# A change to a kernel

A Trainium2 kernel in Tile. Each change is traced through the code before it is run; then its result is given, and at the end why.

## The inputs

From the reference program:

~~~python
D_MODEL = 1024
BATCH = 1
SEQ = 512
DEPTH = 2
GRID_W = 64
CTX_LEN = 256
N_MIXERS = 2
N_POOL_GROUPS = 4
POOL_WINDOWS = (2, 4, 8, 16)
POOL_GROUP_DIM = D_MODEL // N_POOL_GROUPS
HEAD_DIM = 128
N_Q_HEADS = D_MODEL // HEAD_DIM
N_KV_HEADS = 2
Q_PER_KV = N_Q_HEADS // N_KV_HEADS
QKV_DIM = (N_Q_HEADS + 2 * N_KV_HEADS) * HEAD_DIM
ROPE_THETA = 10000.0
Q_BLOCK = 128
D_FF = 4 * D_MODEL
N_MOD = 6
EPS = 1e-6
N_POOL_LAYERS = (DEPTH + 1) // 2
N_ATTN_LAYERS = DEPTH // 2
kernel_name = 'hybrid_pool_attn_dit_block'
_drawn_inputs = setup_inputs
def setup_inputs(seed: int = 0) -> dict:
    key = jax.random.key(seed)
    ks = jax.random.split(key, 20)
    f32 = jnp.float32
    nrm = lambda k, shape: jax.random.normal(k, shape, f32)
    gain = lambda k, shape: 1.0 + 0.05 * nrm(k, shape)
    return {
        'x': nrm(ks[0], (BATCH, SEQ, D_MODEL)),
        'c': nrm(ks[1], (BATCH, D_MODEL)),
        'ctx': nrm(ks[2], (BATCH, CTX_LEN, D_MODEL)),
        'c_ctx': nrm(ks[3], (D_MODEL,)),
        'w_ada': nrm(ks[4], (DEPTH, D_MODEL, N_MOD * D_MODEL)) * (0.5 * D_MODEL ** -0.5),
        'b_ada': 0.01 * nrm(ks[5], (DEPTH, N_MOD * D_MODEL)),
        'g_mix_pre': gain(ks[6], (DEPTH, D_MODEL)),
        'g_mix_post': gain(ks[7], (DEPTH, D_MODEL)),
        'g_mlp_pre': gain(ks[8], (DEPTH, D_MODEL)),
        'g_mlp_post': gain(ks[9], (DEPTH, D_MODEL)),
        'w_pool': nrm(ks[10], (N_POOL_LAYERS, N_POOL_GROUPS, POOL_GROUP_DIM, POOL_GROUP_DIM)) * POOL_GROUP_DIM ** -0.5,
        'pool_scale': 1.0 + 0.1 * nrm(ks[11], (N_POOL_LAYERS, D_MODEL)),
        'w_qkv': nrm(ks[12], (N_ATTN_LAYERS, D_MODEL, QKV_DIM)) * D_MODEL ** -0.5,
        'g_q': gain(ks[13], (N_ATTN_LAYERS, HEAD_DIM)),
        'g_k': gain(ks[14], (N_ATTN_LAYERS, HEAD_DIM)),
        'w_o': nrm(ks[15], (N_ATTN_LAYERS, D_MODEL, D_MODEL)) * D_MODEL ** -0.5,
        'w_mlp_in': nrm(ks[16], (DEPTH, D_MODEL, D_FF)) * D_MODEL ** -0.5,
        'w_mlp_out': nrm(ks[17], (DEPTH, D_FF, D_MODEL)) * D_FF ** -0.5,
    }
def setup_inputs(seed=0):
    import zlib
    import numpy as np
    out = dict(_drawn_inputs(seed))
    spreads = {}
    factors = {'g_mix_pre': 3.306, 'g_mix_post': 2.891, 'g_mlp_post': 2.846, 'g_q': 8.0, 'g_k': 8.0}
    for name, (base, spread) in spreads.items():
        noise = np.random.default_rng([zlib.crc32(name.encode()), seed]).standard_normal(out[name].shape)
        drawn = base * np.exp(spread * noise) if base else spread * noise
        out[name] = __import__('jax').numpy.asarray(drawn.astype(out[name].dtype))
    for name, factor in factors.items():
        out[name] = (out[name] * factor).astype(out[name].dtype)
    return out
~~~

## The kernel

This version passes the check below. Parts that the changes do not touch are left out, as marked.

~~~python
from contextlib import ExitStack
import numpy as np
import concourse.bass as bass
from concourse import mybir
from concourse._compat import with_exitstack
from concourse.masks import make_identity
F32 = mybir.dt.float32
F32R = mybir.dt.float32r
BF16 = mybir.dt.bfloat16
AF = mybir.ActivationFunctionType
ALU = mybir.AluOpType
AX = mybir.AxisListType
PSUM = bass.MemoryType.PSUM
P = 128
D = 1024
KT = D // P
LAT = 512
CTX = 256
TOK = LAT + CTX
NL = LAT // P
NT = TOK // P
# ... lines 22 to 27 left out
HALO = 8
BW = P + 2 * HALO
SEGS = ((0, LAT), (LAT, CTX))
SH1, SC1, GT1, SH2, SC2, GT2 = range(6)
TC_OPTS = dict(schedule_with_timeline_sim=True)
class Steps:
    def __init__(self):
        self.items = []
    def at(self, t, fn, *args):
        self.items.append((t, len(self.items), fn, args))
    def run(self):
        for _, _, fn, args in sorted(self.items, key=lambda z: z[:2]):
            fn(*args)
@with_exitstack
def backbone(ctx: ExitStack, tc, x, c, ctx_in, c_ctx, w_ada, b_ada, g_mix_pre, g_mix_post,
             g_mlp_pre, g_mlp_post, w_pool, pool_scale, w_qkv, g_q, g_k, w_o, w_mlp_in,
             w_mlp_out, rope, band, out):
    nc = tc.nc
    sy, ve, sc, gp, te = nc.sync, nc.vector, nc.scalar, nc.gpsimd, nc.tensor
    const = ctx.enter_context(tc.tile_pool(name="const", bufs=1))
# ... lines 48 to 52 left out
    def residents(stack):
        pool = stack.enter_context(tc.tile_pool(name="residents", bufs=1, side="right"))
        return (pool.tile([P, NT, D], F32, name="xr"), pool.tile([P, 2, D], F32, name="gate"),
                pool.tile([P, D], BF16, name="junk"))
    xr, gate, junk = residents(held[0])
    psA = ctx.enter_context(tc.tile_pool(name="psA", bufs=2, space=PSUM))
    psB = ctx.enter_context(tc.tile_pool(name="psB", bufs=4, space=PSUM))
    spill = ctx.enter_context(tc.tile_pool(name="spill", bufs=1, space=bass.MemoryType.DRAM)).tile([P, NT, D], F32, name="spill")
    acc = const.tile([P, NT * D], F32, name="acc")
# ... lines 62 to 64 left out
    cond = const.tile([P, KT, 32], F32, name="cond")
    sel = const.tile([P, 32], F32, name="sel")
    mods = [const.tile([P, 48, 2], F32, name=f"mods{i}") for i in range(2)]
    avec = [[const.tile([P, KT, 2], F32, name=f"avec{i}{s}") for s in range(2)] for i in range(2)]
    nhalf = const.tile([P, 4], F32, name="nhalf")
    grow = const.tile([P, 2, HD], F32, name="grow")
    ra = const.tile([P, 2 * KT * TOK], F32R, name="ra")
# ... lines 72 to 77 left out
    def open_units():
# ... lines 79 to 81 left out
        unit.extend(units[:, 4096 * i: 4096 * (i + 1)] for i in range(2))
    hH = ra[:, 0:KT * TOK].rearrange("p (k n) -> p k n", n=TOK)
    hL = ra[:, KT * TOK:].rearrange("p (k n) -> p k n", n=TOK)
    accv = acc.rearrange("p (t n) -> p t n", n=D)
    def raw_load(src, width, pool=None):
        t = (pool or pools[0]).tile([P, 2048], F32, tag="raw", name="raw")
        d = sy.dma_start(t.rearrange("p (a b) -> p a b", b=width), src)
        if pinned[0]:
            tc.keep_in_program_order(d)
        return t
    def work_tile():
        return tmp.tile([P, D], F32, tag="t", name="work")
    def sm_tile(tag):
        return small.tile([P, 8], F32, tag=tag, name=tag, bufs=2 if tag == "gc" else 8)
    def split_halves(raw, hi, lo):
        for q in range(2):
            z = slice(1024 * q, 1024 * q + 1024)
            sc.copy(hi[:, z], raw[:, z])
            ve.tensor_tensor(out=lo[:, z], in0=raw[:, z], in1=hi[:, z], op=ALU.subtract)
    def split(raw, hi, lo, pin=False, pool_hi=False, pool_lo=False, q=None):
        if q is not None:
            raw, hi, lo = (z[:, 512 * q:512 * q + 512] for z in (raw, hi, lo))
        a = gp.tensor_copy(hi, raw) if pool_hi else sc.copy(hi, raw)
        if pin:
            tc.keep_in_program_order(a)
        b = (gp if pool_lo else ve).tensor_tensor(out=lo, in0=raw, in1=hi, op=ALU.subtract)
        if pin:
            tc.keep_in_program_order(b)
    HALVES, THIRDS = ((0, 512), (512, 512)), ((0, 512), (512, 256), (768, 256))
    class Ring:
        def __init__(self, slots, halves=False):
            self.slots, self.n, self.halves = slots, 0, halves
        def load(self, src, width, pin=False, wait=None):
            raw = raw_load(src, width, rawp)
# ... lines 116 to 120 left out
            elif wait is None:
                split(raw, hi, lo, pin)
            else:
                wait.append((raw, hi, lo))
            f = lambda a: a.rearrange("p (k n) -> p k n", n=width)
            return f(hi), f(lo)
    def mean_square(src, ss, n):
        sc.activation(junk[:, 0:src.shape[-1]], src, AF.Square, scale=float(D) ** -0.5, accum_out=ss[:, n:n + 1])
        sc.activation(ss[:, n + 4:n + 5], ss[:, n:n + 1], AF.Identity, bias=ss[:, n + 3:n + 4] if n else eps)
    def rstd(ss, parts):
        r = sm_tile("rs")
        gp.tensor_tensor(out=r[:, 0:1], in0=ss[:, parts + 3:parts + 4], in1=nhalf[:, 0:1], op=ALU.pow)
        return r
    def row_rstd(src):
        ss = sm_tile("ss")
        mean_square(src, ss, 0)
        return rstd(ss, 1)
    make_identity(nc, ident)
    onesr = const.tile([P, 2], F32R, name="onesr")
    ve.memset(nhalf, -0.5)
# ... lines 141 to 146 stand in the diff
    row = lambda a: a.rearrange("l (r p) -> (l r) p", p=P)
    xt = x.rearrange("b (t p) d -> p (b t) d", p=P)
    ct = ctx_in.rearrange("b (t p) d -> p (b t) d", p=P)
    xload = lambda t: sy.dma_start(xr[:, t, :], xt[:, t, :] if t < NL else ct[:, t - NL, :])
# ... lines 151 to 166 stand in the diff
    pp = psB.tile([P, 512], F32, tag="b", name="pp")
    te.transpose(pp[:, 128:256], pr2, ident)
    te.transpose(pp[:, 0:128], pr1, ident)
    ve.tensor_reduce(out=sel, in_=ident.rearrange("p (j c) -> p c j", c=32), axis=AX.X, op=ALU.add)
    sc.activation(cond[:, :, 0:2].rearrange("p k c -> p c k"),
                  pp[:, 160:176].rearrange("p (c k) -> p c k", k=KT), AF.Silu)
    ve.tensor_copy(cols, pp[:, 0:128])
    ve.tensor_copy(gpc, pp[:, 128:160])
    parts, seeded, stale = {}, {}, [0]
    adaps = {}
    def ada_mm(i, m, c0, width, u):
        nk = 2048 // width
# ... lines 179 to 202 stand in the diff
                         in1=cols[:, i * 48 + at: i * 48 + at + w].unsqueeze(2).broadcast_to([P, w, nc_]),
                         op=ALU.add)
        if m in (SC1, SC2):
            s = 0 if m == SC1 else 1
            g0 = 96 + s * 16 + i * KT + 2 * j
            ve.scalar_tensor_tensor(out=avec[i][s][:, 2 * j:2 * j + w, 0:nc_], in0=mods[i][:, at:at + w, 0:nc_],
                                    scalar=1.0,
                                    in1=cols[:, g0:g0 + w].unsqueeze(2).broadcast_to([P, w, nc_]),
                                    op0=ALU.add, op1=ALU.mult)
    def ada_sum(i, m, j, nc_, part):
        raw = raw_load(w_ada[i, :, m * D + j * 256: m * D + (j + 1) * 256]
                       .rearrange("(k p) n -> p k n", p=P), 256).rearrange("p (k n) -> p k n", n=256)
        rows = []
        for c in range(nc_):
            r = small.tile([P, 256], F32, tag="rows", name="rows", bufs=3)
            z = ve.tensor_scalar(out=r, in0=raw[:, 0, :], scalar1=cond[:, 0, c:c + 1], scalar2=None, op0=ALU.mult)
            rows.append(r)
            tc.keep_in_program_order(z)
        for k in range(1, KT):
            for c, r in enumerate(rows):
                ve.scalar_tensor_tensor(out=r, in0=raw[:, k, :], scalar=cond[:, k, c:c + 1], in1=r,
                                        op0=ALU.mult, op1=ALU.add)
        for c, r in enumerate(rows):
            ve.transpose(raw[:, c, :], r)
        ve.tensor_reduce(out=part.rearrange("p (c g) -> p c g", c=nc_),
                         in_=raw[:, 0:nc_, :].rearrange("p c (g q) -> p c g q", q=32), axis=AX.X, op=ALU.add)
    def ada_fin(i, m, parts, nc_):
        n = 4 * nc_
        ps = psB.tile([P, 512], F32, tag="b", name="psada")
        stale[0] = 4
        for a in range(4):
            te.matmul(ps[32 * a:32 * a + 32, 0:2 * n], sel,
                      parts.rearrange("p (u c b a) -> p a u b c", c=nc_, b=2, a=4)[:, a], start=True, stop=True)
        ada_out(i, m, 0, ps[:, 0:2 * n], nc_, 8)
    def gate_cols(i, m, ci):
        gc = sm_tile("gc")
        g0 = (0 if m == GT1 else 16) + i * KT
        z = ve.tensor_tensor(out=gc, in0=mods[i][:, m * KT:(m + 1) * KT, ci], in1=gpc[:, g0:g0 + KT],
                         op=ALU.mult)
        if (i, m) == (1, GT2):
            tc.keep_in_program_order(z)
        return gc
    def gate_rows(i, m, ci):
        gc = gate_cols(i, m, ci)
        for h in range(2):
            ps = psB.tile([P, 512], F32, tag="b", name="psg")
            for k in range(4):
                te.matmul(ps[:, k * P:(k + 1) * P], gc[:, 4 * h + k:4 * h + k + 1].broadcast_to([P, P]), ident,
                          start=True, stop=True)
            sc.copy(gate[:, ci, 512 * h:512 * h + 512], ps)
    def gate_diag(i, m, ci, to=None):
        to = ci if to is None else to
        gc = gate_cols(i, m, ci)
        gh = small.tile([P, 2, KT], F32R, tag="gh", name="gh", bufs=2)
        ve.tensor_copy(gh[:, 0, :], gc)
        ve.tensor_tensor(out=gh[:, 1, :], in0=gc, in1=gh[:, 0, :], op=ALU.subtract)
        dg = [tmp.tile([P, KT, P], F32R, tag="t", name="diag") for _ in range(2)]
        for z, d in enumerate(dg):
            ve.tensor_tensor(out=d, in0=ident.unsqueeze(1).broadcast_to([P, KT, P]),
                             in1=gh[:, z, :].unsqueeze(2).broadcast_to([P, KT, P]), op=ALU.mult)
        for h in range(2):
            ps = psB.tile([P, 512], F32, tag="b", name="psg")
            for z, d in enumerate(dg):
                te.matmul(ps, onesr[:, 0:1].broadcast_to([P, P]), d[:, 4 * h:4 * h + 4, :], start=(z == 0), stop=(z == 1))
            sc.copy(gate[:, to, 512 * h:512 * h + 512], ps)
    slot = [0] * NL + [1] * (NT - NL)
    def gated(t, dst, src, n0, n1, pool=False):
        return (gp if pool else ve).tensor_tensor(out=dst[:, n0:n1], in0=src, in1=gate[:, slot[t], n0:n1], op=ALU.mult)
    def residual(t, y, n0=0, n1=D):
        ve.scalar_tensor_tensor(out=xr[:, t, n0:n1], in0=y[:, n0:n1], scalar=rs[t][:, 0:1],
                                in1=xr[:, t, n0:n1], op0=ALU.mult, op1=ALU.add)
    def scaled(dst, t, r):
        ve.tensor_scalar(out=dst, in0=xr[:, t, :], scalar1=r[:, 0:1], scalar2=None, op0=ALU.mult)
    def modulated_pair(t, i, s, hi, lo, works, wide, fine, on_act):
# ... lines 277 to 279 left out
        else:
            place, split2 = lambda z, ks: z[:, ks, slice(t * P, (t + 2) * P)], lambda z: z
        ci = 0 if t < NL else 1
        sh = (SH1, SH2)[s] * KT
        pss = []
        for q in range(4):
            if not wide:
                ps = psB.tile([P, 2, 256], F32, tag="b", name="psx")
            elif q % 2 == 0:
                both = psA.tile([P, 4, 256], F32, tag="a", name="psx")
            if wide:
                ps = both[:, 2 * (q % 2):2 * (q % 2) + 2, :]
            for kk in range(2):
                k = 2 * q + kk
                for u in range(2):
                    te.transpose(ps[:, kk, u * P:(u + 1) * P], works[u][:, k * P:(k + 1) * P], ident)
            pss.append(ps)
        for q in range(4):
            h = works[q // 2][:, 512 * (q % 2):512 * (q % 2) + 512].rearrange("p (k n) -> p k n", n=256)
            for kk in range(2):
                k = 2 * q + kk
                sa, b = avec[i][s][:, k, ci:ci + 1], mods[i][:, sh + k, ci:ci + 1]
                if not on_act[k]:
                    ve.tensor_scalar(out=h[:, kk, :], in0=pss[q][:, kk, :], scalar1=sa, scalar2=b,
                                     op0=ALU.mult, op1=ALU.add)
                else:
                    sc.activation(h[:, kk, :], pss[q][:, kk, :], AF.Identity, scale=sa, bias=b)
            if fine:
                ks = slice(2 * q, 2 * q + 2)
                sc.copy(place(hi, ks), split2(h))
                ve.tensor_tensor(out=place(lo, ks), in0=split2(h), in1=place(hi, ks), op=ALU.subtract)
            elif q % 2:
                ks = slice(2 * q - 2, 2 * q + 2)
                h = works[q // 2].rearrange("p (k n) -> p k n", n=256)
                sc.copy(place(hi, ks), split2(h))
                ve.tensor_tensor(out=place(lo, ks), in0=split2(h), in1=place(hi, ks), op=ALU.subtract)
    gflat = gate.rearrange("p a n -> p (a n)")
    bands = gflat[:, 0:12 * BW].rearrange("p (v g n) -> p v g n", v=3, g=4)
    edges = gflat[:, 12 * BW:12 * BW + 64].rearrange("p (v g n) -> p v g n", v=2, g=4)
    for v, c in ((0, HALO), (1, P)):
# ... lines 320 to 341 stand in the diff
    def rows_b(t):
        scaled(accv[:, t, :], t, rs[t])
    def centred(k):
        for ci, (t0, ln) in enumerate(SEGS):
            sa = avec[0][0][:, k, ci:ci + 1]
            d = accv[:, t0 // P:(t0 + ln) // P, k * P:(k + 1) * P]
            hi, lo = (z[:, k, t0:t0 + ln].rearrange("p (t n) -> p t n", n=P) for z in (hH, hL))
            sc.activation(hi, d, AF.Copy, scale=sa)
            ve.scalar_tensor_tensor(out=lo, in0=d, scalar=sa, in1=hi, op0=ALU.mult, op1=ALU.subtract)
    def clipped():
        w = work_tile()
        for ci, (t0, ln) in enumerate(SEGS):
            ends = lambda z: z[:, :, t0:t0 + ln].rearrange("p k (a n) -> p k a n", n=HALO)[:, :, 0:ln // HALO:ln // HALO - 1, :]
            h = w[:, 128 * ci:128 * ci + 128].rearrange("p (k v n) -> p k v n", k=KT, v=2)
            e = w[:, 256 + 128 * ci:384 + 128 * ci].rearrange("p (k v n) -> p k v n", k=KT, v=2)
            ve.tensor_tensor(out=e.rearrange("p k v n -> p k (v n)"), in0=wsum,
                             in1=mods[0][:, SH1 * KT:SH1 * KT + KT, ci:ci + 1].broadcast_to([P, KT, 2 * HALO]),
                             op=ALU.mult)
            ve.tensor_tensor(out=h, in0=ends(hH), in1=ends(hL), op=ALU.add)
            ve.tensor_tensor(out=h, in0=h, in1=e, op=ALU.add)
            ve.tensor_copy(ends(hH), h)
            ve.tensor_tensor(out=ends(hL), in0=h, in1=ends(hH), op=ALU.subtract)
    wpH, wpL = rb[:, 0:2048], rb[:, 2048:4096]
    wp3H = wpH.rearrange("p (k n) -> p k n", n=256)
    wp3L = wpL.rearrange("p (k n) -> p k n", n=256)
    pw = []
    def pool_weights():
# ... lines 369 to 378 stand in the diff
        pss = [pp_[:, 0, :], pp_[:, 1, :]]
        for g in range(4):
            seq = [(a, b, k) for k in (2 * g, 2 * g + 1) for a, b in ((hH, wp3H), (hH, wp3L), (hL, wp3H))]
            for n, (a, b, k) in enumerate(seq):
                te.matmul(pss[g // 2][:, (g % 2) * 256:(g % 2 + 1) * 256], a[:, k, sl], b[:, k, :],
                          start=(n == 0), stop=(n == len(seq) - 1))
        mix[t] = pp_
    def pool_ms(t):
        ss = sm_tile("ss")
        for q in range(2):
            mean_square(mix[t][:, q], ss, q)
        rs[t] = rstd(ss, 2)
    def pool_b(t):
        for q in range(2):
            gated(t, accv[:, t, :], mix[t][:, q], 512 * q, 512 * q + 512)
    def norm_r(t, half=False):
        y = yg.pop(t, accv[:, t, :])
        for h in range(2 if half else 1):
            residual(t, y, *((512 * h, 512 * h + 512) if half else (0, D)))
    def norm_s(t, half=False):
# ... lines 399 to 401 left out
        ss = sm_tile("ss")
# ... lines 403 to 405 left out
    def norm_c(t, act, pool):
        r = rs[t][:, 0:1]
        if act:
            sc.activation(accv[:, t, :], xr[:, t, :], AF.Copy, scale=r)
        else:
            (gp if pool else ve).tensor_scalar(out=accv[:, t, :], in0=xr[:, t, :], scalar1=r, scalar2=None,
                                               op0=ALU.mult)
    turned = {}
    def turn_c(t, act):
# ... lines 415 to 420 left out
        else:
            ve.tensor_scalar(out=d, in0=xr[:, t, :], scalar1=r, scalar2=None, op0=ALU.mult)
    accp = acc.rearrange("p (q k n) -> p q k n", q=NT // 2, n=256)
    def turn_pair(q, on_act):
        src = turned.pop(q)
        for kk in range(4):
            ps = psB.tile([P, 2, 256], F32, tag="b", name="psx")
            for k in range(2):
                for u in range(2):
                    te.transpose(ps[:, k, u * P:(u + 1) * P], src[:, D * u + (2 * kk + k) * P:D * u + (2 * kk + k + 1) * P],
                                 ident)
            (sc.copy if on_act[kk] else ve.tensor_copy)(accp[:, q, 2 * kk:2 * kk + 2, :], ps)
    def modulated(k, on_act):
        for ci, qs in enumerate((slice(0, 2), slice(2, 3))):
            h = accp[:, qs, k, :]
            sa, b = avec[0][1][:, k, ci:ci + 1], mods[0][:, SH2 * KT + k, ci:ci + 1]
            if on_act:
                sc.activation(h, h, AF.Identity, scale=sa, bias=b)
            else:
                ve.tensor_scalar(out=h, in0=h, scalar1=sa, scalar2=b, op0=ALU.mult, op1=ALU.add)
        place = lambda z: z[:, k].rearrange("p (h q n) -> p q h n", h=2, n=P)
        h = accp[:, :, k, :].rearrange("p q (h n) -> p q h n", n=P)
        sc.copy(place(hH), h)
        ve.tensor_tensor(out=place(hL), in0=h, in1=place(hH), op=ALU.subtract)
    def norm_pair(t, i, s, hi, lo, wide, fine, on_act):
        modulated_pair(t, i, s, hi, lo, [accv[:, t, :], accv[:, t + 1, :]], wide, fine, on_act)
# ... lines 447 to 454 left out
    class Inner:
        def __init__(self, g, w, aH, aL, hid, chunks_of, ntok):
            self.w, self.a, self.ntok = w, (aH, aL), ntok
            self.hid = hid and [z.rearrange("p (f n) -> p f n", n=ntok) for z in hid]
            self.chunks, self.pieces = chunks_of(g)
            self.ps = {}
        def part(self, c, f, ks=range(KT)):
            (wH, wL), (aH, aL) = self.w, self.a
            if f not in self.ps:
                self.ps[f] = psA.tile([P, 2, 512], F32, tag="a", name="psin")
            ps, fs = self.ps[f], slice(f * P, (f + 1) * P)
            for k in ks:
                for n, (w, a) in enumerate(((wH, aH), (wH, aL), (wL, aH))):
                    for bank, o, t0, ln in self.chunks[c]:
                        te.matmul(ps[:, bank, o:o + ln], w[:, k, fs], a[:, k, t0:t0 + ln],
                                  start=(k == 0 and n == 0), stop=(k == KT - 1 and n == 2))
        def relu(self, f):
            r = work_tile()[:, 0:self.ntok]
            for b0, nb, ln, t0 in self.pieces:
                sc.activation(r[:, t0:t0 + nb * ln].rearrange("p (b n) -> p b n", n=ln),
                              self.ps[f][:, b0:b0 + nb, 0:ln], AF.Relu)
            return r
# ... lines 477 to 486 stand in the diff
                    self.part(c, f)
                if f and between:
                    between()
                self.square(f)
    ring = Ring(unit)
    place_of = [(t % 2) * 3 + t // 2 for t in range(NT)]
    HN = TOK // 2
    quad = lambda z, u, h: [z[:, 4 * u + k, HN * h:HN * h + HN] for k in range(4)]
    A11, A12, A21, A22 = ((quad(hH, u, h), quad(hL, u, h)) for h in range(2) for u in range(2))
    S = {}
    def sums():
        for t in (1, 2, 0, 3, 4, 5):
            tc.keep_in_program_order(sy.dma_start(spill[:, t], xr[:, t]))
# ... lines 500 to 505 left out
        at = {1: (f[:, 0:n4], f[:, n4:2 * n4]), 2: (f[:, 2 * n4:3 * n4], f[:, 3 * n4:4 * n4]),
              4: (u[:, 0:n4], u[:, n4:2 * n4])}
        k4 = lambda z: [z[:, HN * k:HN * k + HN] for k in range(z.shape[-1] // HN)]
        for n, (hi, lo) in at.items():
# ... lines 510 to 513 left out
        def put(n, j, a, b, op):
            hs = slice(2 * HN * j, 2 * HN * j + 2 * HN)
            wide = lambda z: z.rearrange("p (k q n) -> p k q n", k=2, n=P)
            w = work_tile()[:, 0:2 * HN]
# ... lines 518 to 520 left out
            sc.copy(hi, w)
            ve.tensor_tensor(out=lo, in0=w, in1=hi, op=ALU.subtract)
            return wide(w)
        for j in range(2):
            a11, a21, a12, a22 = (src[:, u, h, 2 * j:2 * j + 2] for u in range(2) for h in range(2))
            w1 = put(1, j, a21, a22, ALU.add)
            w2 = put(2, j, w1, a11, ALU.subtract)
            put(4, j, a12, w2, ALU.subtract)
            put(3, j, a11, a21, ALU.subtract)
    def weights_sums(g):
# ... lines 531 to 534 left out
        def put(reg, src, n):
            hi, lo = reg[:, 0:n], reg[:, n:2 * n]
            sc.copy(k4(hi), src)
            ve.tensor_tensor(out=k4(lo), in0=src, in1=k4(hi), op=ALU.subtract)
# ... lines 539 to 541 left out
        tt = work_tile()
        t1, t2 = k4(tt[:, 0:512]), k4(tt[:, 512:1024])
        ve.tensor_tensor(out=t1, in0=b12, in1=b11, op=ALU.subtract)
        ve.tensor_tensor(out=t2, in0=b22, in1=t1, op=ALU.subtract)
        T1, T2 = put(unit[1][:, 2048:4096], k4(tt), 1024)
        tu = work_tile()
        ve.tensor_tensor(out=k4(tu[:, 0:512]), in0=b22, in1=b12, op=ALU.subtract)
        ve.tensor_tensor(out=k4(tu[:, 512:1024]), in0=b21, in1=t2, op=ALU.subtract)
        def put3(m0, nm, src):
            hi, lo = (z[:, 0:4, HN + P * m0:HN + P * (m0 + nm)].rearrange("p k (m n) -> p m k n", n=P) for z in (hH, hL))
            sc.copy(hi, src)
            ve.tensor_tensor(out=lo, in0=src, in1=hi, op=ALU.subtract)
            return [tuple([z[:, m, k] for k in range(4)] for z in (hi, lo)) for m in range(nm)]
        T3, T4 = put3(0, 2, tu.rearrange("p (m k n) -> p m k n", m=2, n=P))
        B22, = put3(2, 1, b22.unsqueeze(1))
        return [(B11, A11), (T1, S[1]), (T2, S[2]), (B21, A12), (T3, S[3]), (B22, S[4]), (T4, A22)]
    class Seven:
        def __init__(self, products, hid):
            self.products = products
            self.a, self.ntok = (hH, hL), TOK
            self.hid = [z.rearrange("p (f n) -> p f n", n=TOK) for z in hid]
        def chain(self, bank, n, start, stop):
            (wH, wL), (aH, aL) = self.products[n]
            for k in range(4):
                for m, (w, a) in enumerate(((wH, aH), (wH, aL), (wL, aH))):
                    te.matmul(bank, w[k], a[k], start=start and k == 0 and m == 0, stop=stop and k == 3 and m == 2,
                              skip_group_check=True)
        def run(self, between=None):
            px, py = (psA.tile([P, 2, 512], F32, tag="a", name="psin") for _ in range(2))
            a, b, c, e = px[:, 0, 0:HN], px[:, 1, 0:HN], py[:, 0, 0:HN], py[:, 1, 0:HN]
            r0, r1 = (work_tile()[:, 0:TOK] for _ in range(2))
            self.chain(a, 0, True, False)
            sc.copy(b, a)
            self.chain(e, 1, True, True)
            sc.copy(r1[:, 0:HN], e)
            self.chain(a, 2, False, False)
            sc.copy(c, a)
# ... lines 579 to 590 left out
            for f, r in enumerate((r0, r1)):
                sc.activation(r, r, AF.Square)
                sc.copy(hi[:, f, :], r)
                ve.tensor_tensor(out=lo[:, f, :], in0=r, in1=hi[:, f, :], op=ALU.subtract)
    def w_in(i, g, rg, pin=False, wait=None):
        return rg.load(w_mlp_in[i, :, g * 256:(g + 1) * 256].rearrange("(k p) n -> p k n", p=P), 256, pin, wait)
    def w_out(i, g, rg, pin=False):
        return rg.load(w_mlp_out[i, g * 256:(g + 1) * 256, :].rearrange("(k p) n -> p k n", p=P), D, pin)
    st = Steps()
    for t in range(NT):
        st.at([2.965, 5.5, 6.559, 8.059, 9.559, 12.094][t], rows_a, t)
        st.at([5.159, 8.462, 12.185, 11.882, 11.6, 13.1][t], rows_b, t)
    def ada_units(m, c0, width, times, fin):
# ... lines 604 to 622 stand in the diff
    raws = []
    st.at(58.95, lambda: first.append(Inner(0, w_in(0, 0, ring, False, raws), hH, hL, hids0[0], chunks0, TOK)))
    for q in range(4):
        st.at(61 + q, lambda q: split(*raws[0], False, False, False, q), q)
    st.at(66.95, open_units)
    order = (1, 2, 0, 3, 4, 5)
    for n, t in enumerate(order):
        p = [31.5, 34.7, 47.3, 50.4, 53.5, 56.6][n]
        y = [43.5, 44.5, 51.5, 54.6, 57.7, 60.8][n]
        st.at(p, pool_a, t)
        st.at(p + 3, pool_ms, t)
        st.at(y, pool_b, t)
# ... lines 635 to 639 left out
    for k in range(KT):
# ... lines 641 to 646 left out
    def out_mm(i, parts, t, cols=HALVES):
        at_ = place_of[t] if i == 0 else t
        ts_ = slice(at_ * P, (at_ + 1) * P)
        seeded[t] = i == 0 and parts[0][0] > 0 and len(parts) == 1 and t in (1, 4) and stale[0] <= 0
        stale[0] -= 2
        pss = [psB.tile([P, 512], F32, tag="b", name="pso") for _ in cols]
        if seeded[t]:
            for (c0, w), ps in zip(cols, pss):
                sc.copy(ps, accv[:, t, c0:c0 + w])
        seq = [(a, f, w) for (_, (hi, lo), (wH, wL)) in parts for f in range(2)
               for a, w in ((hi, wH), (hi, wL), (lo, wH))]
        order = [(n, h) for n in range(len(seq)) for h in range(len(cols))]
        if len(parts) > 1:
            order.sort(key=lambda z: (z[0] >= (9 if cols == HALVES else 0), z[1]))
        for n, h in order:
            a, f, w = seq[n]
            te.matmul(pss[h][:, 0:cols[h][1]], a[:, f, ts_], w[:, f, cols[h][0]:sum(cols[h])],
                      start=(n == 0 and not seeded[t]), stop=(n == len(seq) - 1), skip_group_check=seeded[t])
        pso[t] = pss
    def out_ev(i, parts, t, cols=HALVES):
# ... lines 667 to 673 stand in the diff
                ve.tensor_tensor(out=d, in0=d, in1=ps[:, 0:w], op=ALU.add)
    def finish(i, parts, order, last, also=()):
        st = Steps()
        for z in also:
            st.at(*z)
        for n, t in enumerate(order):
            cols = THIRDS if (i, t) == (1, NL - 1) else HALVES
            st.at(5.2 * n, out_mm, i, parts, t, cols)
            st.at(5.2 * n + 5.2, out_ev, i, parts, t, cols)
            last(st, n, t)
        st.run()
    def mlp0(inner, hids, order, extra, mid, last, before_last):
# ... lines 686 to 692 left out
        for g in range(NG - 1):
# ... lines 694 to 704 left out
            else:
                for t in range(NT):
# ... lines 707 to 710 left out
    def mlp1(inner, last):
        nonlocal xr, gate, junk
        for t in range(NL):
            sy.dma_start(spill[:, t], xr[:, t])
# ... lines 715 to 727 left out
        M = [accv[:, 4:6, 0:512], accv[:, 2:4, 512:1024], accv[:, 0:2, 0:512], accv[:, 2:4, 0:512],
             m7, accv[:, 4:6, 512:1024], accv[:, 0:2, 512:1024]]
        operand = [0, 1, 2, 3, 4, 0, 1]
        def put(slot_, src, pin=False):
            hi, lo = slot_
            for z in (sc.copy(hi, src), ve.tensor_tensor(out=lo, in0=src, in1=hi, op=ALU.subtract)):
                if pin:
                    tc.keep_in_program_order(z)
        def both(n, a, b, op, pin=False):
            w = h2(work_tile()[:, 0:n])
            z = ve.tensor_tensor(out=w, in0=a, in1=b, op=op)
            if pin:
                tc.keep_in_program_order(z)
# ... lines 741 to 745 left out
        def squares(inner, q):
            for f in range(2):
                inner.part(len(inner.chunks) - 1, f)
                sc.activation(F[:, q, f, :], inner.relu(f), AF.Square)
            return F[:, q, :, 0:256], F[:, q, :, 256:512]
        def product(n, first_):
            (aH, aL), (wH, wL) = X[operand[n]], W[n]
            for t in range(2):
                ps = psB.tile([P, 512], F32, tag="b", name="pso")
                seq = [(a[:, f, t * P:t * P + P], w[:, f, :]) for f in range(2) for a, w in ((aH, wH), (aH, wL), (aL, wH))]
                for m, (a, w) in enumerate(seq):
                    te.matmul(ps, a, w, start=(m == 0), stop=(m == len(seq) - 1))
                if first_:
                    sc.copy(M[n][:, t], ps)
# ... lines 760 to 765 left out
        for p in range(NG // 2 - 1):
            put(W[0], b11, p == 0)
            put(W[1], both(1024, b22, b12, ALU.subtract, p == 0), p == 0)
# ... lines 769 to 771 left out
            put(X[1], both(512, a11, a21, ALU.subtract))
            t1 = both(1024, b12, b11, ALU.subtract, p == 0)
            t2 = both(1024, b22, t1, ALU.subtract, p == 0)
            put(W[4], t1, p == 0)
            t4 = both(1024, t2, b21, ALU.subtract, p == 0)
# ... lines 777 to 783 left out
            w1 = both(512, a21, a22, ALU.add)
# ... lines 785 to 788 left out
            w2 = both(512, w1, a11, ALU.subtract)
            put(X[0], w2)
            product(1, p == 0)
            put(X[1], both(512, a12, w2, ALU.subtract))
# ... lines 793 to 801 left out
        for q in range(2):
# ... lines 803 to 807 left out
            wo_.append((hi, lo))
# ... lines 809 to 811 left out
        for q in range(2):
            last_.append(inner_of(NG - 2 + q, half_(4 + q)))
            last_[q].run()
            if q == 0:
# ... lines 816 to 820 left out
                add(m4, m7_, m4, ALU.subtract)
                add(m7_, m7_, m5)
        closing.close()
        xr, gate, junk = residents(ctx)
        for t in range(NL):
            sy.dma_start(xr[:, t], spill[:, t])
        finish(1, [(NG - 2 + q, last_[q].hid, wo_[q]) for q in range(2)], range(NL), last, ((5.1, gate_diag, 1, GT2, 0),))
    dual = [(0, GT2, 2), (1, SC1, 2), (1, SH1, 2)]
    lone = [(1, m, 1) for m in (GT1, SC2, SH2)]
    work, due = [], []
    for n in range(12):
        work.append((*dual[n // 4], n % 4, 64 * (n // 4 % 2)))
        work.append((*lone[n // 4], n % 4, 128 + 32 * (n // 4 % 2)))
    def ada_step():
# ... lines 835 to 837 left out
        if work:
            i, m, nc_, j, at = work.pop(0)
            ada_sum(i, m, j, nc_, parts[0][:, at + 8 * nc_ * j:at + 8 * nc_ * j + 8 * nc_])
            if j == 3:
                due.append((2, i, m, parts[0][:, at:at + 32 * nc_], nc_))
    def mid0(g):
        if g:
            ada_step()
    def head_gains():
        sy.dma_start(grow[:, 0, :], g_q[0].partition_broadcast(P))
        sy.dma_start(grow[:, 1, :], g_k[0].partition_broadcast(P))
        ve.tensor_scalar(out=grow[:, 0, :], in0=grow[:, 0, :], scalar1=float(HD) ** -0.5, scalar2=None, op0=ALU.mult)
    def extra0(g):
        if g == 1:
            pinned[0] = False
        if g == 4:
            head_gains()
# ... lines 855 to 861 stand in the diff
    vL = rb[:, 4608:6144].rearrange("p (t n) -> p t n", n=256)
    q32 = acc[:, 0:NL * D].rearrange("p (t n) -> p t n", n=D)
    tabs = acc[:, 4 * D:6 * D].rearrange("p (w s t n) -> p w s t n", w=2, s=2, t=NL)
    swap = lambda a, o: a.rearrange("p (h o d) -> p h o d", o=2, d=32)[:, :, o, :]
    def rope_load():
        ropes = rope.rearrange("s (t p) n -> p s t n", p=P)
        for w in range(2):
            for s in range(2):
                sy.dma_start(tabs[:, w, s], ropes[:, s])
    def rope_tables():
        for w in (1, 0):
            g = grow[:, w, :]
            ve.tensor_tensor(out=tabs[:, w, 0], in0=tabs[:, w, 0],
                             in1=g.unsqueeze(1).broadcast_to([P, NL, HD]), op=ALU.mult)
            for o in range(2):
                d = tabs[:, w, 1].rearrange("p t (h o d) -> p t h o d", o=2, d=32)[:, :, :, o, :]
                ve.tensor_tensor(out=d, in0=d, in1=swap(g, 1 - o).unsqueeze(1).broadcast_to([P, NL, 2, 32]),
                                 op=ALU.mult)
    b3 = lambda a: a.rearrange("p (h d) -> p h d", d=HD)
    def project(t, ws):
        ps = psB.tile([P, 512], F32, tag="b", name="psq")
        sl = slice(t * P, (t + 1) * P)
        for k in range(KT):
            wH, wL = ws[k // 4]
            for n, (a, w) in enumerate(((hH, wH), (hH, wL), (hL, wH))):
                te.matmul(ps, a[:, k, sl], w[:, k % 4, :], start=(k == 0 and n == 0),
                          stop=(k == KT - 1 and n == 2))
        return ps
    def head_rstd(ps, nh):
        ss, ms, r = sm_tile("ss"), sm_tile("ms"), sm_tile("rs")
        for h in range(nh):
            sc.activation(junk[:, 0:HD], ps[:, h * HD:(h + 1) * HD], AF.Square, accum_out=ss[:, h:h + 1])
        gp.tensor_scalar(out=ms[:, 0:nh], in0=ss[:, 0:nh], scalar1=1.0 / HD, scalar2=EPS, op0=ALU.mult, op1=ALU.add)
        gp.tensor_tensor(out=r[:, 0:nh], in0=ms[:, 0:nh], in1=nhalf[:, 0:nh], op=ALU.pow)
        return r
    def head_norm(ps, r, nh, w, t, out_):
        n = nh * HD
        kn = work_tile()
        a = kn[:, 0:n]
        ve.tensor_tensor(out=b3(a), in0=b3(ps[:, 0:n]), in1=r[:, 0:nh].unsqueeze(2).broadcast_to([P, nh, HD]),
                         op=ALU.mult)
        if t >= NL:
            ve.tensor_tensor(out=b3(out_), in0=b3(a), in1=grow[:, w, :].unsqueeze(1).broadcast_to([P, nh, HD]),
                             op=ALU.mult)
            return
        b = kn[:, 512:512 + n]
        for o in range(2):
            s4 = lambda z, q: z.rearrange("p (h e o d) -> p h e o d", e=2, o=2, d=32)[:, :, :, q, :]
            ve.tensor_tensor(out=s4(b, o), in0=s4(a, 1 - o),
                             in1=swap(tabs[:, w, 1, t, :], o).unsqueeze(1).broadcast_to([P, nh, 2, 32]),
                             op=ALU.mult)
        ve.tensor_tensor(out=b3(a), in0=b3(a), in1=tabs[:, w, 0, t, :].unsqueeze(1).broadcast_to([P, nh, HD]),
                         op=ALU.mult)
        ve.tensor_tensor(out=out_, in0=a, in1=b, op=ALU.add)
    chunks, qring, raw0 = {}, [], []
    def w_chunk(ch, kk, wait=None, pin=False):
        chunks.setdefault(ch, []).append(
            qring[0].load(w_qkv[0, 512 * kk:512 * kk + 512, 512 * ch:512 * ch + 512]
                      .rearrange("(k p) n -> p k n", p=P), 512, pin, wait))
    pj = {}
    def norm_a(t, cols=HALVES):
        ss = sm_tile("ss")
        for n, (c0, w) in enumerate(cols):
            mean_square(accv[:, t, c0:c0 + w], ss, n)
        rs[t] = rstd(ss, len(cols))
    def norm_g(t, pool=False, cols=HALVES):
        yg[t] = work_tile()
        for c0, w in cols:
            z = gated(t, yg[t], accv[:, t, c0:c0 + w], c0, c0 + w, pool)
            if cols == THIRDS:
                tc.keep_in_program_order(z)
    def kv_a(t):
        pj[t] = project(t, chunks[2])
    def kv_e(t):
        ps = pj[t]
        sc.copy(vH[:, t, :], ps[:, 256:512])
        ve.tensor_tensor(out=vL[:, t, :], in0=ps[:, 256:512], in1=vH[:, t, :], op=ALU.subtract)
        pj[t] = ps, head_rstd(ps, NKV)
    def kv_b(t):
        ps, r = pj[t]
# ... lines 942 to 944 left out
    def kv_c(t):
        kf = pj[t]
        pk = psB.tile([P, 512], F32, tag="b", name="pk")
        for h in range(NKV):
            te.transpose(pk[:, h * P:(h + 1) * P], kf[:, h * HD:(h + 1) * HD], ident)
        pk3 = pk[:, 0:256].rearrange("p (h n) -> p h n", n=P)
        sl = slice(t * P, (t + 1) * P)
        sc.copy(kTH[:, :, sl], pk3)
        ve.tensor_tensor(out=kTL[:, :, sl], in0=pk3, in1=kTH[:, :, sl], op=ALU.subtract)
# ... lines 954 to 956 left out
        ps = pj[ch, t]
        pj[ch, t] = ps, head_rstd(ps, 4)
    def q_b(ch, t):
        ps, r = pj[ch, t]
        head_norm(ps, r, 4, 0, t, q32[:, t, 512 * ch:512 * ch + 512])
    def last0(st, n, t):
# ... lines 963 to 974 left out
        if t < NL:
# ... lines 976 to 980 left out
        if n == 5:
            st.at(18.4, rope_load)
            st.at(18.4, rope_tables)
            st.at(5.5, lambda: split(*raw0[0], True, False, True))
            raws = []
            st.at(31.3, w_chunk, 2, 1, raws)
            st.at(31.3, lambda: split(*raws[0], False, False, True, 0))
            st.at(31.301, lambda: split(*raws[0], False, False, True, 1))
            st.at(31.302, lambda: split(*raws[0], False, False, True, 2))
            st.at(31.303, lambda: split(*raws[0], False, True, False, 3))
            st.at(52, w_chunk, 0, 0, raws)
            st.at(52.01, lambda: split(*raws[1], True, False, False))
            st.at(61, w_chunk, 0, 1, raws)
            st.at(61.01, lambda: split(*raws[2], True, False, False))
            st.at(61.1, w_chunk, 1, 0, raws)
            st.at(61.11, lambda: split(*raws[3], True, False, False))
            st.at(83, w_chunk, 1, 1, raws)
            st.at(83.01, lambda: split(*raws[4], True, False, False))
            attention(st, 102.5, 2.7)
            output(st, 102.5 + 2.7 * 43.691)
    def before0():
        nonlocal xr, gate, junk
        S["held"].close()
        xr, gate, junk = residents(held[1])
        gate_diag(0, GT2, 0)
        gate_diag(0, GT2, 1)
        for t in (4, 5, 0, 1, 2, 3):
            sy.dma_start(xr[:, t], spill[:, t])
        qring.append(Ring([unit[0], unit[2], unit[1]]))
# ... lines 1010 to 1015 left out
    pTH = unit[2][:, 0:NT * LAT].rearrange("p (s n) -> p s n", n=LAT)
    pTL = unit[1][:, 0:NT * LAT].rearrange("p (s n) -> p s n", n=LAT)
    pbuf = lambda i: (xr[:, 4, 0:TOK], xr[:, 5, 0:TOK], gate[:, 1, 0:TOK], acc[:, 4 * D:4 * D + TOK])[i]
    aring = Ring([ra[:, 8192:12288], unit[0], unit[1], unit[2]])
    def wo_unit(ch, kk, wait=None):
# ... lines 1021 to 1030 left out
        ve.tensor_tensor(out=qL, in0=pq, in1=qH, op=ALU.subtract)
    def s_scores(i):
# ... lines 1033 to 1035 left out
        ps = psA.tile([P, 2, 512], F32, tag="a", name="pss")
# ... lines 1037 to 1042 left out
        sm = sm_tile("sm")
        ve.tensor_reduce(out=sm[:, 0:1], in_=v, axis=AX.XY, op=ALU.max, negate=True)
# ... lines 1045 to 1047 left out
    def s_norm(i):
        sm, p = smx[i], pbuf(i % 4)
# ... lines 1050 to 1054 left out
    def s_turn(i):
        _, t = steps[i]
# ... lines 1057 to 1078 left out
        ve.tensor_tensor(out=oL[:, h, qs], in0=po[:, 0:256], in1=oH[:, h, qs], op=ALU.subtract)
# ... lines 1080 to 1092 left out
        for c0, width in attn_cols(ch, t):
# ... lines 1094 to 1104 left out
        for n, ((c0, width), ps) in enumerate(zip(attn_cols(ch, t), ps1[t])):
# ... lines 1106 to 1111 left out
        at = lambda i, fn, *args: st.at(base + unit_t * i, fn, *args)
# ... lines 1113 to 1125 left out
        for kk in range(2):
# ... lines 1127 to 1137 left out
        at = lambda i, fn, *args: st.at(base + i, fn, *args)
# ... lines 1139 to 1182 left out
def _pool_bands():
# ... lines 1184 to 1198 left out
    bands = np.concatenate([inner, edges], axis=1).astype(np.float32)
# ... lines 1200 to 1217 left out
~~~

## The check

Each version is built for the chip and then run in the instruction-level simulator with its race detector on. The run must end, and the outputs must be finite and agree with the reference within bounds. A version can fail by a data race, a semaphore race, a deadlock, NaN or inf, wrong values, a read of memory that it has not written, or a refusal by the build. The simulator fills memory that was never written with NaN and refuses most reads of bytes that still belong to an earlier tile. Tile gives a tile its slot at its first write; tiles of one tag take their slots in the order in which the code first writes them, while other ready work may be reordered; a deadlock over slots is found when the kernel is built.

## Change 1, to the kernel above

~~~diff
--- before.py
+++ after.py
@@ -141,6 +141,7 @@
     ve.memset(eps, EPS)
     ve.memset(cond, 0.0)
     ve.tensor_scalar(out=onesr, in0=ident[:, 0:2], scalar1=0.0, scalar2=1.0, op0=ALU.mult, op1=ALU.add)
+    sc.activation(sm_tile("sm")[:, 7:8], nhalf[:, 0:1], AF.Silu)
     pr1 = work_tile()[:, 0:P]
     pr2 = work_tile()[:, 0:P]
     ve.memset(pr2, 0.0)
@@ -151,16 +152,16 @@
     xload(0)
     sy.dma_start(pr2[32:40, :], row(c))
     sy.dma_start(pr2[40:48, :], c_ctx.rearrange("(r p) -> r p", p=P))
+    sy.dma_start(gate.rearrange("p a n -> p (a n)")[:, 8 * BW:12 * BW + 64], band[:, 0:4 * BW + 64])
     xload(1)
     sy.dma_start(pr2[0:16, :], row(g_mix_post))
     sy.dma_start(pr2[16:32, :], row(g_mlp_post))
     xload(2)
-    sy.dma_start(gate.rearrange("p a n -> p (a n)")[:, 8 * BW:12 * BW + 64], band[:, 0:4 * BW + 64])
+    sy.dma_start(pr1[0:96, :], row(b_ada))
     xload(3)
-    sy.dma_start(pr1[0:96, :], row(b_ada))
     sy.dma_start(pr1[96:112, :], row(g_mix_pre))
+    sy.dma_start(pr1[112:128, :], row(g_mlp_pre))
     xload(4)
-    sy.dma_start(pr1[112:128, :], row(g_mlp_pre))
     xload(5)
     wsum = grow.rearrange("p a n -> p (a n)")[:, 0:16 * KT].rearrange("p (k n) -> p k n", k=KT)
     sy.dma_start(wsum, band[:, 4 * BW + 64:].rearrange("p (k n) -> p k n", k=KT))
@@ -179,24 +180,26 @@
         raw = raw_load(w_ada[i, u * nk * P:(u + 1) * nk * P, m * D + c0:m * D + c0 + width]
                        .rearrange("(k p) n -> p k n", p=P), width).rearrange("p (k n) -> p k n", n=width)
         if u == 0:
-            adaps[i, m, c0] = [psB.tile([P, 512], F32, tag="b", name="psada") for _ in range(width // 512)]
+            adaps[i, m, c0] = psB.tile([P, 512], F32, tag="b", name="psada")
+        ps = adaps[i, m, c0]
         for kk in range(nk):
             k = u * nk + kk
-            q = 32 * (k % 4)
-            for h, ps in enumerate(adaps[i, m, c0]):
+            for h in range(width // 512):
+                q = 32 * (h * nk + kk)
                 te.matmul(ps[q:q + 32, :], cond[:, k, :], raw[:, kk, 512 * h:512 * h + 512],
-                          start=(k < 4), stop=(k >= 4), skip_group_check=True)
+                          start=(u == 0), stop=(k >= KT - nk), skip_group_check=True)
     def ada_sel(i, m, c0, width):
-        pss = adaps.pop((i, m, c0))
-        rows = work_tile()[:, 0:width]
-        for h, ps in enumerate(pss):
-            ve.transpose(rows[:, 512 * h:512 * h + 512], ps)
-        nb = width // P
+        ps = adaps.pop((i, m, c0))
+        rows = work_tile()[:, 0:512]
+        ve.transpose(rows, ps)
         v = rows.rearrange("p (b a x) -> p a x b", a=4, x=32)[:, :, 0:2, :]
+        n, nb = width // 512, width // P
         for a in range(4):
-            te.matmul(pss[0][32 * a:32 * a + 32, 0:2 * nb].rearrange("p (b c) -> p c b", c=2), sel, v[:, a],
-                      start=True, stop=True)
-        ada_out(i, m, c0 // 256, pss[0][:, 0:2 * nb], 2, nb)
+            for h in range(n):
+                z = slice(P // n * h, P // n * (h + 1))
+                te.matmul(ps[32 * a:32 * a + 32, 8 * h:8 * h + 8].rearrange("p (b c) -> p c b", c=2),
+                          sel[z], v[z, a], start=True, stop=True)
+        ada_out(i, m, c0 // 256, ps[:, 0:2 * nb], 2, nb)
     def ada_out(i, m, j, ps, nc_, w=2):
         at = m * KT + 2 * j
         ve.tensor_tensor(out=mods[i][:, at:at + w, 0:nc_], in0=ps.rearrange("p (b c) -> p b c", c=nc_),
@@ -320,22 +323,31 @@
         ve.tensor_copy(bands[:, v], bands[:, 2])
         ve.tensor_copy(bands[:, v, :, c:c + HALO], edges[:, v])
     means = {}
-    def mean_mm(k):
+    def mean_mm(k, q, narrow=False):
         g = k // 2
-        ps = psA.tile([P, 2, 512], F32, tag="a", name="psm")
-        for q, n in ((0, NL), (1, NT - NL)):
-            for i in range(n):
-                v = 0 if i == 0 else (1 if i == n - 1 else 2)
-                lo = max(i * P - HALO, 0)
-                hi = min((i + 1) * P + HALO, n * P)
-                c0 = lo - (i * P - HALO)
-                te.matmul(ps[:, q, lo:hi], accv[:, q * NL + i, k * P:(k + 1) * P],
-                          bands[:, v, g, c0:c0 + hi - lo], start=(i == 0), stop=(i == n - 1),
-                          skip_group_check=True)
-        means[k] = ps
+        if q == 0:
+            if narrow:
+                means[k] = [psB.tile([P, 512], F32, tag="b", name="psm") for _ in range(2)]
+            else:
+                both = psA.tile([P, 2, 512], F32, tag="a", name="psm")
+                means[k] = [both[:, z, :] for z in range(2)] + [both]
+        n = (NL, NT - NL)[q]
+        for i in range(n):
+            v = 0 if i == 0 else (1 if i == n - 1 else 2)
+            lo = max(i * P - HALO, 0)
+            hi = min((i + 1) * P + HALO, n * P)
+            c0 = lo - (i * P - HALO)
+            te.matmul(means[k][q][:, lo:hi], accv[:, q * NL + i, k * P:(k + 1) * P],
+                      bands[:, v, g, c0:c0 + hi - lo], start=(i == 0), stop=(i == n - 1),
+                      skip_group_check=True)
     def mean_ev(k, on_act):
-        (sc.copy if on_act else ve.tensor_copy)(accv[:, :, k * P:(k + 1) * P],
-                                                means.pop(k).rearrange("p q (t n) -> p (q t) n", n=P)[:, 0:NT, :])
+        ps, d = means.pop(k), accv[:, :, k * P:(k + 1) * P]
+        tiles = lambda z: z.rearrange("p (t n) -> p t n", n=P)
+        if len(ps) == 3:
+            (sc.copy if on_act else ve.tensor_copy)(d, ps[2].rearrange("p q (t n) -> p (q t) n", n=P)[:, 0:NT, :])
+        else:
+            sc.copy(d[:, 0:NL], tiles(ps[0]))
+            ve.tensor_copy(d[:, NL:NT], tiles(ps[1][:, 0:CTX]))
     rs, mix, yg, first = {}, {}, {}, []
     def rows_a(t):
         rs[t] = row_rstd(xr[:, t, :])
@@ -369,10 +381,15 @@
         wraw = raw_load(w_pool[0].rearrange("g (k p) n -> p (g k) n", p=P), 256)
         pscale = rawp.tile([P, 2048], F32, tag="raw", name="pscale")[:, 0:D]
         sy.dma_start(pscale, pool_scale[0].partition_broadcast(P))
-        w4 = wraw.rearrange("p (g k n) -> p g k n", k=2, n=256)
-        ve.tensor_tensor(out=w4, in0=w4, in1=pscale.rearrange("p (g n) -> p g n", n=256).unsqueeze(2)
-                         .broadcast_to([P, 4, 2, 256]), op=ALU.mult)
-        pw.append((wraw, wpH, wpL))
+        pw.extend((wraw, pscale))
+    def pool_split(g):
+        z = slice(512 * g, 512 * g + 512)
+        wraw, pscale = pw
+        w4 = wraw[:, z].rearrange("p (k n) -> p k n", n=256)
+        ve.tensor_tensor(out=w4, in0=w4, in1=pscale[:, 256 * g:256 * g + 256].unsqueeze(1).broadcast_to([P, 2, 256]),
+                         op=ALU.mult)
+        sc.copy(wpH[:, z], wraw[:, z])
+        ve.tensor_tensor(out=wpL[:, z], in0=wraw[:, z], in1=wpH[:, z], op=ALU.subtract)
     def pool_a(t):
         sl = slice(t * P, (t + 1) * P)
         pp_ = psA.tile([P, 2, 512], F32, tag="a", name="pspool")
@@ -477,10 +494,9 @@
         def square(self, f):
             hi, lo = self.hid
             r = self.relu(f)
-            q = work_tile()[:, 0:self.ntok]
-            sc.activation(hi[:, f, :], r, AF.Square)
-            ve.tensor_tensor(out=q, in0=r, in1=r, op=ALU.mult)
-            ve.tensor_tensor(out=lo[:, f, :], in0=q, in1=hi[:, f, :], op=ALU.subtract)
+            sc.activation(r, r, AF.Square)
+            sc.copy(hi[:, f, :], r)
+            ve.tensor_tensor(out=lo[:, f, :], in0=r, in1=hi[:, f, :], op=ALU.subtract)
         def run(self, between=None):
             for f in range(2):
                 for c in range(len(self.chunks)):
@@ -604,19 +620,21 @@
         for u, t in enumerate(times):
             st.at(t, ada_mm, 0, m, c0, width, u)
         st.at(fin, ada_sel, 0, m, c0, width)
-    st.at(13.5, pool_weights)
-    st.at(17, lambda: split(*pw[0], False, False, False))
-    ada_units(SC1, 0, 512, (18.3, 21), 21.5)
-    ada_units(SC1, 512, 512, (23.7, 26.4), 26.9)
+    ada_units(SC1, 0, 512, (14, 17), 17.1)
+    st.at(17.2, pool_weights)
+    ada_units(SC1, 512, 512, (23.7, 26.4), 26.5)
     ada_units(GT1, 0, 1024, (29.1, 31.8, 33, 35), 35.1)
     ada_units(SH1, 0, 1024, (39.9, 42.6, 45.3, 47), 47.1)
     ada_units(SC2, 0, 1024, (50.7, 53.4, 56.1, 58.8), 58.9)
     ada_units(SH2, 0, 512, (64.2, 66.9), 66.91)
     ada_units(SH2, 512, 512, (66.92, 66.93), 66.94)
     for k in range(KT):
-        st.at(13.2 + 1.75 * k, mean_mm, k)
-        st.at(14.5 + 1.75 * k, mean_ev, k, k % 2 == 0)
-        st.at([22.2, 23.2, 24.2, 25.2, 28, 29, 30, 31][k], centred, k)
+        st.at([8, 8.1, 8.2, 17, 18.7, 20.4, 22.1, 23.8][k], mean_mm, k, 0, k == 2)
+        st.at([12.6, 12.7, 12.8, 17.01, 18.71, 20.41, 22.11, 23.81][k], mean_mm, k, 1)
+        st.at([15, 15.5, 16, 18.5, 20.2, 21.9, 23.6, 25.3][k], mean_ev, k, k % 2 == 0)
+        st.at([20, 21, 22, 23, 28, 29, 30, 31][k], centred, k)
+    for g in range(4):
+        st.at([24, 25, 27, 28][g], pool_split, g)
     for c in range(2):
         st.at(43 + .1 * c, gate_rows, 0, GT1, c)
     st.at(47.2, clipped)
@@ -667,7 +685,7 @@
         for (c0, w), ps in zip(cols, pso[t]):
             d = accv[:, t, c0:c0 + w]
             if parts[0][0] == 0:
-                ve.tensor_copy(d, ps)
+                sc.copy(d, ps)
             elif seeded[t]:
                 sc.copy(d, ps)
             else:
@@ -855,7 +873,7 @@
         if g:
             ada_step()
         if g == 2:
-            sc.activation(sm_tile("sm")[:, 7:8], nhalf[:, 0:1], AF.Exp)
+            tc.keep_in_program_order(sc.activation(sm_tile("sm")[:, 7:8], nhalf[:, 0:1], AF.Exp))
     kTH = rb[:, 0:1536].rearrange("p (h n) -> p h n", n=TOK)
     kTL = rb[:, 1536:3072].rearrange("p (h n) -> p h n", n=TOK)
     vH = rb[:, 3072:4608].rearrange("p (t n) -> p t n", n=256)
~~~

### Trace

1. The hunks, in the diff's order.
 - Line 141: a Silu activation from `nhalf` into an unused column of an `sm` tile.
 - Lines 151-166: the order of the `sy` loads into `gate`, `pr1` and `xr`; no destination changes.
 - Lines 179-202: `ada_mm` and `ada_sel` use one `psB` bank per unit, and the selector matmul is split over partition halves for width 1024.
 - Lines 320-341: `mean_mm` takes `q` and `narrow`; the `narrow` form uses two `psB` tiles in place of one `psA` tile; `mean_ev` follows.
 - Lines 369-378: the pool weights are scaled and split per group in `pool_split`, into `wpH` and `wpL`.
 - Lines 477-486: `square` squares `r` in place and drops one work tile.
 - Lines 604-622: new times for `ada_units`, `pool_weights`, `mean_mm`, `mean_ev`, `centred` and `pool_split`.
 - Line 667: the first MLP evacuation goes to `sc.copy`.
 - Line 855: the Exp warm-up is pinned in program order.

2. The Silu. `ve.memset(nhalf, -0.5)` precedes it, so its input is written. It writes column 7 of a [P, 8] tile, which is in bounds. The output is never read. It only moves the table load earlier, and this closes.

3. The loads. `pr1` is filled by rows 0:96, 96:112 and 112:128, all issued before `te.transpose(pp[:, 0:128], pr1, ident)`. `gate` columns 8*BW to 12*BW+64 are loaded before `ve.tensor_copy(bands[:, v], bands[:, 2])` in the text. Tile tracks each dependency, so a new place in the queue changes only time.

4. `ada_mm` at width 512: nk = 4 and u = 0, 1. With h = 0, q = 32*kk gives 0, 32, 64, 96. The start flag is set for k = 0..3 and the stop flag for k = 4..7, as before. At width 1024: nk = 2 and u = 0..3. For h = 0, q is 0 and 32; for h = 1, q is 64 and 96. Each quadrant gets k = kk, kk+2, kk+4, kk+6, with start at u = 0 and stop at k >= 6. Does one start flag clear another group's bits? The Trainium skill (PSUM — Partial Sum Buffer) makes the cleared region the bank times the quadrants written, and each group owns one quadrant. No sum is lost.

5. `ada_sel` at width 1024: n = 2, nb = 8. After the 32x32 block transpose, partitions 0-63 hold columns 0-511 and partitions 64-127 hold columns 512-1023. `sel[z]` is [64, 32], `v[z, a]` is [64, 2, 4], and the output `8*h:8*h+8` viewed as (c, b) is [32, 2, 4]. The values agree.

 The row tiles remain. For a = 0, h = 0 contracts partitions 0-63 and h = 1 contracts 64-127, and both write `ps[0:32]` of one bank. These are two row tiles in one bank and quadrant, eight fp32 columns each, with only queue order between them. The Trainium skill's page on PSUM records that writes from different row tiles of one tiling mode into one bank and quadrant raise the collision error at four or more columns. No printed line puts a wait between them. This is a possible PSUM conflict, first reached at `ada_sel` for GT1, time 35.1.

6. The `mean_mm` slots. k = 0 and 1 take the two `psA` slots; k = 2 takes two `psB` tiles. k = 3 starts at 17, after `mean_ev(0)` at 15; k = 4 at 18.7, after `mean_ev(1)` at 15.5. In `psB`, two mean tiles plus one `psada` from 14 make three of four. `mean_ev(2)` at 16 releases its two. No slot cycle appears here.

7. What does `mean_mm(k, 0)` read, and is it written yet? `Steps.run` calls the functions in the order `sorted(self.items, key=lambda z: z[:2])`, so the times fix the order in which the code is traced. The new times for q = 0 are `[8, 8.1, 8.2, 17, ...]`. The call at 8 has k = 0, q = 0, n = NL = 4. It runs i = 0, 1, 2, 3, each reading `accv[:, q * NL + i, k * P:(k + 1) * P]`, hence `accv[:, 0, 0:128]` through `accv[:, 3, 0:128]`.

 The writer is `rows_b(t)`: `scaled(accv[:, t, :], t, rs[t])`. Its times stand in an unchanged line: `[5.159, 8.462, 12.185, 11.882, 11.6, 13.1][t]`. Before time 8 only t = 0 has been written. Tile 1 follows at 8.462, tile 4 at 11.6, tile 3 at 11.882, tile 2 at 12.185 and tile 5 at 13.1.

8. The first trips by hand. The i = 0 matmul reads `accv[:, 0]`, which is written. The i = 1 matmul reads `accv[:, 1, 0:128]`, which no printed line has yet written. The same holds for i = 2 and i = 3, and for k = 1 at 8.1 and k = 2 at 8.2. The old call at 13.2 came after the last `rows_b` at 13.1, so every tile was ready.

 The q = 1 calls at 12.6, 12.7 and 12.8 read `accv[:, 4]`, written at 11.6, and `accv[:, 5]`, written only at 13.1. They are early as well.

9. Could Tile put the reader behind the later writer? Its dependencies follow the order in which instructions are traced. A read traced first and a write traced second form a write-after-read edge, which holds `rows_b(1)` behind the matmul. The order is therefore fixed the wrong way round.

 Could `acc` hold earlier data? It is `const.tile([P, NT * D], F32, name="acc")`, a new tile. Printed setup lines write `cond`, `nhalf`, `eps`, `onesr`, `pr1`, `pr2`, `xr`, `gate` and `grow`, and none writes `acc`. Lines 62-64 and 72-77 are left out; the printed lines show no fill. Even a fill would leave means over missing tiles.

10. `pool_split`. `pw` holds `wraw` and `pscale` from 17.2, and the splits run at 24, 25, 27 and 28. Group g covers `512*g` to `512*g+512`, which is k = 2g, 2g+1 at width 256, viewed [P, 2, 256]; the scale broadcasts to that shape. All four groups precede `pool_a` at 31.5. This is sound.

11. `mean_ev` overwrites `accv[:, :, k*P:(k+1)*P]`, from 15, after both parts of each mean and after all `rows_b`. `centred(0..3)` at 20-23 follows `mean_ev(3)` at 18.5, and `centred(4)` at 28 follows `mean_ev(7)` at 25.3. It reads `avec[0][0]` at k = 0..3 after `ada_sel` at 17.1, and k = 4..7 after 26.5. Those orders hold.

12. `square` writes r in place on ScalarE, then copies it and subtracts, which gives the same function. The `sc.copy(d, ps)` evacuation reads PSUM and writes SBUF, legal for ScalarE. The Exp pin changes only order.

13. Weighing. The early mean matmuls read `accv[:, 1]` to `accv[:, 3]` before their first printed writer, on every schedule, since the traced order is fixed at 8 against 8.462. The row-tile conflict of step 5 comes later. The NaN would also spread onward through the means, but the unwritten read is met first. The forecast is a failure by a read of memory never written.

Verdict before the run: it reads memory that it has not written, or goes out of bounds (chance of passing: 3 in 100).

### Result

The version read memory that it had not written, or went out of bounds.

~~~text
RuntimeError: Attempt to read data for sbuf tensor acc_86 (id: 9) accessed memory that's uninitialized
~~~

## Trying a fix

Steps 7 and 8 found this: acc_86 in the message is the tile `acc`, read through `accv` by `mean_mm` at 8, 8.1 and 8.2 before `rows_b` fills tiles 1 to 3. The calls at 12.6 to 12.8 likewise precede tile 5 at 13.1, so both groups move.

~~~diff
--- before.py
+++ after.py
@@ -630,6 +630,6 @@
     ada_units(SH2, 512, 512, (66.92, 66.93), 66.94)
     for k in range(KT):
-        st.at([8, 8.1, 8.2, 17, 18.7, 20.4, 22.1, 23.8][k], mean_mm, k, 0, k == 2)
-        st.at([12.6, 12.7, 12.8, 17.01, 18.71, 20.41, 22.11, 23.81][k], mean_mm, k, 1)
+        st.at([12.3, 12.4, 12.5, 17, 18.7, 20.4, 22.1, 23.8][k], mean_mm, k, 0, k == 2)
+        st.at([13.2, 13.3, 13.4, 17.01, 18.71, 20.41, 22.11, 23.81][k], mean_mm, k, 1)
         st.at([15, 15.5, 16, 18.5, 20.2, 21.9, 23.6, 25.3][k], mean_ev, k, k % 2 == 0)
         st.at([20, 21, 22, 23, 28, 29, 30, 31][k], centred, k)
~~~

Tiles 0 to 3 are written by 12.185 and tile 5 at 13.1, so every mean now reads written rows, and each evacuation from 15 still follows. Slot order is unchanged: two `psA` tiles, two of four `psB`. Remaining risks are the row tiles of step 5 and the raw tiles that `pool_split` holds until 28 while loads at 23.7 and 26.4 need slots whose number is not printed; neither looks likely to fail the check. Chance of passing: 83 in 100.

The patched version failed with a data race.

~~~text
PsumBankConflict: PSUM bank conflict (core 0): PE WRITE(psada_335) and the earlier PE WRITE(psada_335) both use PSUM bank 7, partitions 0-31, and nothing orders them: the earlier instruction is PE instruction #139 and engine PE is only synchronized with PE instructions through #138. PSUM collision: two Tensor Engine matmuls from different row tiles (stationary operands at SBUF partitions 0 and 64, tiling mode 64x32) write the same PSUM bank quadrant (partitions 0-31 and 0-31) without ordering. The PE array runs different row tiles of one tiling mode concurrently; on trn2 this is NRT error 1004 (PSUM_COLLISION) at 4 or more fp32 columns per matmul and silently wrong sums at 1-2 columns. Order the two with a semaphore wait, or put them on different banks. (neuron-cc's scheduler fences such pairs, in a pass concourse does not run; Tile serializes the accesses to each PSUM bank.)
[cut]
~~~

### A second try, on top of the first

The first fault is gone, and the conflict of step 5, which it hid, now shows. Both writes to psada_335 in bank 7, partitions 0-31, come from `ada_sel` at width 1024. For n = 2, `sel[z]` starts at partition 0 for h = 0 and at 64 for h = 1, and both write `ps[0:32]` for a = 0, eight columns each, as adjacent PE instructions with synchronization only through #138. The change set it off by splitting the contraction into halves. A repair can order the two row tiles or give each its own bank. A second `psB` tile for h = 1 does the latter and keeps the packed accumulation. Each half then covers four 128-column blocks, so `ada_out` runs per half with j raised by 2*h. `ada_fin` contracts all 128 partitions and needs no change.

~~~diff
--- before.py
+++ after.py
@@ -194,11 +194,13 @@
         ve.transpose(rows, ps)
         v = rows.rearrange("p (b a x) -> p a x b", a=4, x=32)[:, :, 0:2, :]
-        n, nb = width // 512, width // P
-        for a in range(4):
-            for h in range(n):
-                z = slice(P // n * h, P // n * (h + 1))
-                te.matmul(ps[32 * a:32 * a + 32, 8 * h:8 * h + 8].rearrange("p (b c) -> p c b", c=2),
+        n = width // 512
+        pss = [ps] + [psB.tile([P, 512], F32, tag="b", name="psada") for _ in range(n - 1)]
+        for h, ph in enumerate(pss):
+            z = slice(P // n * h, P // n * (h + 1))
+            for a in range(4):
+                te.matmul(ph[32 * a:32 * a + 32, 0:8].rearrange("p (b c) -> p c b", c=2),
                           sel[z], v[z, a], start=True, stop=True)
-        ada_out(i, m, c0 // 256, ps[:, 0:2 * nb], 2, nb)
+        for h, ph in enumerate(pss):
+            ada_out(i, m, c0 // 256 + 2 * h, ph[:, 0:8], 2, 4)
     def ada_out(i, m, j, ps, nc_, w=2):
         at = m * KT + 2 * j
~~~

Each bank now receives selector writes from one row tile only, and its four writes go to different quadrants. `ada_out` fills columns 0-3 and 4-7 of the unit, the same eight as before. The new risk is one more `psB` slot while `ada_sel` runs: two of four are held, and the printed users of `psB` near those times release theirs. A left-out user or a further hidden fault remains possible. Chance of passing: 82 in 100.

The patched version passed the check.

The passing run confirms both repairs together (the patched version was not run on a chip). The time changes were also run alone: the read of `acc` was no longer reported and the run stopped at the bank conflict, though the two groups of times were not tried apart. The patch cures both faults. It gives up the earliest mean starts, 8 to 8.2, though 12.3 to 12.5 still precede the original 13.2, and uses a second `psB` tile in each `ada_sel` of width 1024.

## Why change 1 failed

For `acc`, the deciding rule, that memory must be written before it is read, comes from the check; the order comes from `Steps.run`, whose sorted times fix the traced order. In the original kernel the first `mean_mm` stood at 13.2, after every `rows_b`.

The second fault has its own rule. Two matmuls from different row tiles of one tiling mode that write one bank and quadrant need an order between them. The check states it, and the Trainium skill's page on PSUM names the same collision; queue order on the Tensor engine is not enough. Before the change, each selector matmul in `ada_sel` contracted all 128 partitions, so no second row tile wrote there.

By the code a chip would be harmed by both (not run): the means would be formed from whatever bytes `acc` held, and the selector sums could collide.

The trace in hindsight. The forecast was right. Steps 7 and 8 decided it by setting 8 against 8.462, and step 9 fixed the direction of the dependency.

Step 9 rested partly on left-out lines for the absence of a fill of `acc`; the first message settles that no fill covered the bytes read. The first run stopped before the conflict of step 5, and the next run reached it, so that step was a second real fault, not only a possible one. Step 13 ranked the two correctly. The forecast of the first try named the row tiles as a risk but thought them unlikely to fail the check, which the run contradicted. Step 6's slot reasoning is not contradicted: the patched version, with one more `psB` tile in the wide `ada_sel`, was built and passed.

To carry over. When a change moves a reader in a time-sorted list of steps, list the times of the writers of every tile that its loop reads, and compare the earliest read with the latest of those writes. When it splits a contraction over partitions into row tiles of one tiling mode and the parts write one bank and quadrant, give each row tile its own bank, order the writes with a semaphore wait, or keep the contraction whole.
